# A change to a kernel

A Trainium2 kernel in raw Bass. Each change is traced through the code before it is run; then its result is given, and at the end why.

## The inputs

From the reference program:

~~~python
D_MODEL = 1024
BATCH = 1
SEQ = 512
DEPTH = 2
CTX_LEN = 256
GRID_W = 64
BLOCK = 128
WINDOW = 128
ROPE_BASE = 10000.0
EPS = 1e-6
NEG_INF = -1e30
H_A = 8
HKV_A = 2
G_A = H_A // HKV_A
HD_A = 64
SCALE_A = HD_A ** -0.5
H_B = 8
Q_LORA = 384
KV_LORA = 256
NOPE_B = 64
ROPE_B = 32
V_B = 64
SCALE_B = (NOPE_B + ROPE_B) ** -0.5
W_C = 512
CONV_K = 3
W_BRANCH = 512
IN_SIZES = (H_A * HD_A, HKV_A * HD_A, HKV_A * HD_A, W_BRANCH,
            Q_LORA, KV_LORA, ROPE_B, W_BRANCH,
            W_C, W_C, W_C, W_BRANCH,
            D_MODEL, D_MODEL, D_MODEL)
D_IN = sum(IN_SIZES)
HEAD_DIM = 64
Q_BLOCK = 128
NEG_BIG = -1e30
F_MIN = 1e-6
A_HEADS = 6
A_KV_HEADS = 2
ROPE_THETA = 10000.0
B_HEADS = 4
B_KEY_DIM = 64
B_CHUNK = 64
C_HEADS = 6
C_KV_HEADS = 2
C_BRANCHES = ((128, 1), (512, 4), (2048, 16))
D_FF = 2816
CONV_W = 3
A_W = A_HEADS * HEAD_DIM
B_W = B_HEADS * HEAD_DIM
B_K = B_HEADS * B_KEY_DIM
C_W = C_HEADS * HEAD_DIM
MIX_W = A_W + B_W + C_W
IN_W = sum(SPLITS)
def setup_inputs(seed=0):
    out = dict(first_inputs(seed))
    for name, value in second_inputs(seed + 1).items():
        if name != "x":
            out[name + "_2"] = value
    return out
def setup_inputs(seed=0):
    import zlib
    import numpy as np
    out = dict(_drawn_inputs(seed))
    spreads = {}
    factors = {'sink': 8.0,
     'g_qa': 8.0,
     'g_kva': 8.0,
     'b_ada_2': 2.681,
     'norm_g_2': 4.975,
     'a_q_norm_2': 8.0,
     'a_k_norm_2': 8.0,
     'b_out_norm_2': 8.0,
     'c_q_norm_2': 8.0,
     'c_k_norm_2': 8.0,
     'conv_b_2': 7.842}
    for name, (base, spread) in spreads.items():
        noise = np.random.default_rng([zlib.crc32(name.encode()), seed]).standard_normal(out[name].shape)
        drawn = base * np.exp(spread * noise) if base else spread * noise
        out[name] = jnp.asarray(drawn.astype(out[name].dtype))
    for name, factor in factors.items():
        out[name] = (out[name] * factor).astype(out[name].dtype)
    return out
~~~

## The kernel

This version passes the check below. Parts that the changes do not touch are left out, as marked.

~~~python
import numpy as np
import concourse.bass as bass
from concourse import mybir
from contextlib import ExitStack
F32 = mybir.dt.float32
F32R = mybir.dt.float32r
I32 = mybir.dt.int32
ALU = mybir.AluOpType
ACT = mybir.ActivationFunctionType
AX = mybir.AxisListType
P = 128
DM = 1024
KD = DM // P
SEQ = 512
CTX = 256
NT = SEQ + CTX
# ... lines 17 to 38 left out
    rows = []
# ... lines 40 to 63 left out
    for name, key, source, start, n in rows:
# ... lines 65 to 78 left out
def constants():
# ... lines 80 to 90 left out
    rows = SEQ // 64
# ... lines 92 to 101 left out
    after = np.where(k <= q, 0.0, NEG).astype(np.float32)
# ... lines 103 to 109 left out
    count = np.zeros(d.shape, np.float64)
# ... lines 111 to 133 left out
class Ledger:
    def __init__(self, known):
        self.known, self.events, self.count = known, {}, {}
    def up(self, sem, key=None):
        n = self.count[sem.name] = self.count.get(sem.name, 0) + 1
        if key is not None:
            assert (sem.name, key) not in self.events, (sem.name, key)
            self.events[sem.name, key] = n
        return sem, 1
    def at(self, sem, key):
        if sem.name.startswith("evacuated"):
            return self.events["use", key]
        return self.known[sem.name, key] if self.known else 1
    def slot(self, key):
        return self.events["slot", key]
def program(nc, D, out, known, stop=None):
    led = Ledger(known)
    up, at = led.up, led.at
    ctx = ExitStack()
    with ctx:
        BASE = 16544
        ctx.enter_context(nc.sbuf_tensor("arena", [P, int(ARENA_KB * 256)], F32))
        def place(name, shape, kb, dt=F32):
            return nc.alloc_sbuf_tensor_at(name, shape, dt, offset=BASE + int(kb * 1024))
        XT = place("XT", [P, KD, NT], 0)
# ... lines 159 to 162 left out
        OUT = place("OUT", [P, KD, NT], R0)
# ... lines 164 to 169 left out
        NRAW, NWS = 3, 2
# ... lines 171 to 174 left out
        CK = RAWK + 34
# ... lines 176 to 191 left out
        GG = place("GG", [P, KD, 2], CK); CK += .0625
# ... lines 193 to 279 left out
        EE = [place(f"EE{i}", [P, SEQ], B0 + 40 + 2 * i) for i in range(4)]
# ... lines 281 to 298 left out
        psum = [ctx.enter_context(nc.psum_tensor(f"ps{g}", [P, 1024], F32)) for g in range(4)]
        def sem(name):
            return ctx.enter_context(nc.semaphore(name))
        product_ready = sem("product_ready")
        evacuated = [sem(f"evacuated{g}") for g in range(4)]
# ... lines 304 to 312 left out
        dve_step = sem("dve_step")
# ... lines 314 to 342 left out
        def pair_probs(eng, a, l, n, h):
            key = (a, l, n, "s")
            if h == 1 and a == "a":
                eng.wait_ge(evacuated[led.slot(key)], at(evacuated[led.slot(key)], key))
            else:
                eng.wait_ge(probs_ready, at(probs_ready, (a, l, n, h)))
# ... lines 349 to 352 left out
        def weight_tiles(slot):
            return SPARE_TILES[slot] if slot in SPARE_TILES else (WH[slot], WL[slot])
        def ring_count():
            return sum(1 for u in units if u[2] and u[3] not in SPARE_TILES)
# ... lines 357 to 362 stand in the diff
            return slice(64 * (head % 2), 64 * (head % 2) + 64)
        def rope_group(head):
            return (2, 1, 3, 0)[head % 4]
        def rope_rows(head):
# ... lines 367 to 370 left out
        def vec(name, key, i=0):
            c = COLUMN[name, key] + i
            return VEC[:, c:c + 1]
        def segs(T):
            return [(0, SEQ)] if T == SEQ else [(0, SEQ), (SEQ, CTX)]
# ... lines 376 to 379 left out
        def latent_units(l):
            got = []
            for j in range(HEADS_B // 2):
                for qb in range(NTB if l == 0 else NXB):
                    keys = [(0, SEQ)] if qb < NXB else []
                    got.append((j, qb, keys + [(SEQ, CTX)]))
            return got
        def window_units(l):
            got = []
            for j in range(HEADS_A // 2):
                for qb in range(NTB if l == 0 else NXB):
                    own, after = [(SEQ, CTX)], []
                    if qb < NXB:
                        first = max(qb - 1, 0)
                        own = [(first * P, (qb - first + 1) * P), (SEQ, CTX)]
# ... lines 395 to 428 left out
        def sum_tile(chunk, v):
# ... lines 430 to 432 left out
            slot = v if chunk[0] == "mod1" else chunk[2] % 2
# ... lines 434 to 480 left out
        def _(pe):
# ... lines 482 to 484 left out
            def open_group(key, g=None):
# ... lines 486 to 491 left out
                if uses[g]:
                    pe.wait_ge(evacuated[g], uses[g])
# ... lines 494 to 496 left out
            def reserve(key, loads, spare=None, after=None):
                slot = ring_count() % NWS if spare is None else spare
# ... lines 499 to 501 left out
            def take(key, loads, spare=None, after=None):
                tiles, n_split = reserve(key, loads, spare, after)
# ... lines 504 to 720 left out
            def got(key):
                g = led.slot(key)
                pe.wait_ge(evacuated[g], at(evacuated[g], key))
# ... lines 724 to 729 left out
            def sum_tokens(tb, ps):
                pe.wait_ge(to_pe, at(to_pe, ((0, "pre"), "sq", tb)))
# ... lines 732 to 769 left out
            ins.then_inc(*up(product_ready, (0, "pre")))
# ... lines 771 to 817 left out
            def first_layer(l, first):
# ... lines 819 to 877 left out
                sum_accumulated((l, "post"), ACC, SQ, T, first)
                return first
            def outputs_by_part():
# ... lines 881 to 885 left out
                    ps = open_group((0, "o", m))
                    channels(ps, unit, KD, 0, P, MH, ML, SEQ, new=None if m else lambda k: (0, "m", k)).then_inc(
                        *up(product_ready, (0, "o", m)))
                for m in range(KD):
# ... lines 890 to 896 stand in the diff
                    channels(ps, held_units[m], KD, 0, P, MH, ML, CTX, midway=midway, tokens0=SEQ).then_inc(
                        *up(product_ready, (0, "oc", m)))
# ... lines 899 to 905 stand in the diff
                for i in range(n):
                    pe.wait_ge(act_out, at(act_out, ((l, name), "sq", i)))
                    for t0, tn in segs(T):
# ... lines 909 to 947 left out
            def latent_attention(l):
# ... lines 949 to 969 left out
                def transposes(n, h):
                    key = ("B", l, n, "s", h)
                    pe.wait_ge(evacuated[led.slot(key)], at(evacuated[led.slot(key)], key))
# ... lines 973 to 1342 left out
                    first = second_layer(l, first)
                    if stop == ("second", l):
                        break
            if stop is None:
# ... lines 1347 to 1353 stand in the diff
            for tb in range(NXB):
                ps = open_group(("outT", tb))
                for k in range(KD):
                    ins = nc.tensor.transpose(ps[:, k * P:(k + 1) * P], XT[:, k, tb * P:(tb + 1) * P], ident)
                ins.then_inc(*up(product_ready, ("outT", tb)))
        split_units = [i for i, u in enumerate(units) if u[2]]
        def w_index(key):
            n = led.events["unit", key]
            return sum(1 for i in split_units if i <= n) - 1
        @block.sync
        def _(sp):
            sp.dma_start(CONST[:, 0:2 * P], D["const1"][:, 0:2 * P]).then_inc(const_in, 16)
            for tb in range(NTB):
                src = D["x"][tb * P:(tb + 1) * P, :] if tb < NXB else D["ctx"][(tb - NXB) * P:(tb - NXB + 1) * P, :]
                sp.dma_start(XIN[:, tb, :], src).then_inc(x_in[tb], 16)
            def vector_loads(b, done):
                for used, source, start, n in VECTOR_BATCHES[b]:
                    dst = VROWS[used:used + n, b * P:(b + 1) * P]
                    if D[source].shape[1] == 64:
                        sp.dma_start(dst[:, 0:64], D[source][start:start + n, :]).then_inc(done, 16)
                        sp.dma_start(dst[:, 64:P], D[source][start:start + n, :]).then_inc(done, 16)
                    else:
                        sp.dma_start(dst, D[source][start:start + n, :]).then_inc(done, 16)
            sp.wait_ge(pool_step, 1)
            vector_loads(0, vec0_in)
            for i in range(4 * FIRST_CHUNKS):
                c, t0, k0 = i // 4, i // 2 % 2 * 512, i % 2 * 4
                src = D["w_mod"][k0 * P:(k0 + 4) * P, c * CHUNK + t0:c * CHUNK + t0 + 512]
                sp.dma_start(WMOD[:, c * KD + k0:c * KD + k0 + 4, t0:t0 + 512],
                             src.rearrange("(k p) n -> p k n", p=P)).then_inc(mod_in[i], 16)
            for n, (key, loads, split, _, _) in enumerate(units):
                if n >= NRAW:
                    if units[n - NRAW][2]:
                        sp.wait_ge(w_low, sum(1 for i in split_units if i <= n - NRAW))
                    else:
                        sp.wait_ge(mod_summed, n - NRAW + 1 - sum(1 for i in split_units if i <= n - NRAW))
                for load in loads:
# ... lines 1391 to 1393 left out
                    if source == "w_kvb_v":
                        for k in range(kt):
                            src = D["w_kvb"][row0 + k * P:row0 + (k + 1) * P, :]
                            src = src.rearrange("p (h c) -> p h c", c=P)[:, :, 64:P]
                            sp.dma_start(dst[:, k, :].rearrange("p (h c) -> p h c", c=64), src).then_inc(
                                loaded[n % NRAW], 16)
                    elif source == "w_branch_a":
                        for half in range(2):
                            src = D["w_branch"][row0 + 256 * half:row0 + 256 * half + 256, col:col + width]
                            sp.dma_start(dst[64 * half:64 * half + 64, :, :],
                                         src.rearrange("(k p) n -> p k n", p=64)).then_inc(loaded[n % NRAW], 16)
                    elif source == "w_out_2":
                        for half in range(2):
                            for k0, first in ((0, 0), (5, A_ROWS + B_ROWS)):
                                src = D[source][row0 + first + 192 * half:row0 + first + 192 * half + 192, col:col + width]
                                sp.dma_start(dst[64 * half:64 * half + 64, k0:k0 + 3, :],
                                             src.rearrange("(k p) n -> p k n", p=64)).then_inc(loaded[n % NRAW], 16)
                        src = D[source][row0 + A_ROWS:row0 + A_ROWS + B_ROWS, col:col + width]
                        sp.dma_start(dst[:, 3:5, :], src.rearrange("(k p) n -> p k n", p=P)).then_inc(loaded[n % NRAW], 16)
                    else:
                        src = D[source][row0:row0 + kt * P, :].rearrange("(k p) n -> p k n", p=P)
                        sp.dma_start(dst, src[:, :, col:col + width]).then_inc(loaded[n % NRAW], 16)
                if n == NRAW - 1:
                    for b in range(1, len(VECTOR_BATCHES)):
                        vector_loads(b, vec_in)
                    sp.dma_start(SINK[:, :], D["sink"].to_broadcast([P, DEPTH * HEADS_A])).then_inc(rope_in, 16)
# ... lines 1420 to 1431 stand in the diff
                if key[0] == "2" and key[2:] == ("wout", 0):
                    l = key[1]
                    sp.wait_ge(product_ready, led.events[product_ready.name, ("2", l, "pv", 3)])
                    sp.dma_start(CBIAS[:, :], D["bias"][:, :]).then_inc(bias_in, 16)
            for tb in range(NXB):
                sp.wait_ge(act_out, at(act_out, ("outT", tb)))
                sp.dma_start(out[tb * P:(tb + 1) * P, :], XOUT[:, tb, :]).then_inc(out_done, 16)
            sp.wait_ge(out_done, 16 * NXB)
        raw_count = {}
        for n, (key, loads, split, _, _) in enumerate(units):
            raw_count[n] = 16 * n_dmas(loads) + (raw_count[n - NRAW] if n >= NRAW else 0)
        def make_ahead(eng, emit):
            done = [0]
            def ahead(key, by=1):
                upto = min(w_index(key) + by, len(split_units) - 1)
                while done[0] <= upto:
                    emit(done[0])
                    done[0] += 1
            return ahead
        @block.scalar
        def _(act):
            A = nc.scalar.activation
            def split_weights(s):
                n = split_units[s]
                act.wait_ge(loaded[n % NRAW], raw_count[n])
                if last_in_slot(n) is not None:
                    act.wait_ge(product_ready, led.events["unit_used", last_in_slot(n)])
# ... lines 1459 to 1463 left out
            def ready(key):
                act.wait_ge(product_ready, at(product_ready, key))
                return psum[led.slot(key)]
            def freed(key):
                return up(evacuated[led.slot(key)], key)
            def value_is_there(n_key, source=None):
                if source:
                    act.wait_ge(evacuated[led.slot(source)], at(evacuated[led.slot(source)], source))
                else:
                    act.wait_ge(split_value, at(split_value, n_key))
# ... lines 1474 to 1483 left out
            def square(key, i, x, sq, T, summed_by):
                if i >= 2 and summed_by == "PE":
                    act.wait_ge(product_ready, at(product_ready, (key, "sq", i - 2)))
                elif i >= 2 and summed_by == "tiles":
                    if i < WIDE + 1:
                        act.wait_ge(product_ready, at(product_ready, (key, "sq", i - 2)))
                elif i >= 2:
                    act.wait_ge(dve_step, at(dve_step, (key, "add", i - 2)))
                return A(sq[i % 2][:, 0:T], x, ACT.Square)
            def square_part(key, i, x, t0, tn, added):
                if i >= 2:
                    act.wait_ge(added, at(added, (key, "add", i - 2)))
                A(SQ[i % 2][:, t0:t0 + tn], x, ACT.Square).then_inc(*up(act_out, (key, "sq", i)))
            def root_blocks(key, blocks):
                ps = ready(key)
                b0, b1 = blocks[0], blocks[-1] + 1
                A(RCOL[:, b0:b1], ps[:, b0:b1], ACT.Sqrt, bias=epsb[:, 0:1], scale=1.0 / DM).then_inc(*freed(key))
# ... lines 1501 to 1511 left out
            for tb in range(NTB):
                ps = ready(("xT", tb))
                A(XT[:, :, tb * P:(tb + 1) * P], ps[:, :].rearrange("p (k t) -> p k t", t=P), ACT.Copy).then_inc(
                    *freed(("xT", tb)))
            value_is_there(None, ("vec", 0))
            act.wait_ge(dve_step, at(dve_step, "zeros"))
# ... lines 1518 to 1522 left out
            act.wait_ge(dve_step, at(dve_step, "lb_max"))
            A(LB[:, 8:16], LB[:, 0:8], ACT.Exp).then_inc(*up(act_out, "lb_exp"))
            def latent_attention(l):
                us, parts = latent_units(l), window_sums(l)
                N = len(us)
                for n in range(N + 3):
# ... lines 1529 to 1545 left out
                    for o, (j, t0, tn, last) in enumerate(parts):
                        if last == n - 3:
                            act.wait_ge(product_ready, at(product_ready, ("B", l, last, "o")))
                            A(YUB[:, j, t0:t0 + tn], psum[3][:, 512 * (o % 2):512 * (o % 2) + tn], ACT.Copy).then_inc(
                                *(freed(("B", l, "sums")) if o == len(parts) - 1 else up(act_out, ("B", l, "sums", o))))
            def window_attention(l):
                us, parts = window_units(l), window_sums(l)
                N = len(us)
                for n in range(N + 3):
# ... lines 1555 to 1561 left out
                    if n < N:
                        keys = window_keys(us[n])
                        for h in range(2):
                            key = ("A", l, n, "s", h)
                            act.wait_ge(evacuated[led.slot(key)], at(evacuated[led.slot(key)], key))
# ... lines 1567 to 1571 left out
                    for o, (j, t0, tn, last) in enumerate(parts):
                        if last == n - 3:
                            act.wait_ge(product_ready, at(product_ready, ("A", l, last, "o")))
                            A(YUA[:, j, t0:t0 + tn], psum[3][:, 512 * (o % 2):512 * (o % 2) + tn], ACT.Copy).then_inc(
# ... lines 1576 to 1582 left out
            def z_high(l, b, j, T):
# ... lines 1584 to 1586 left out
                if j >= 2:
                    value_is_there((l, "y", b, j - 2))
# ... lines 1589 to 1592 left out
            def gates(l, b, T):
                for m0 in range(0, KD, 2):
                    ahead((l, "wb", b, m0))
                    for m in (m0, m0 + 1):
# ... lines 1597 to 1599 left out
                        if m >= 2:
                            old = (l, "br", b, m - 2)
                            act.wait_ge(evacuated[led.slot(old)], at(evacuated[led.slot(old)], old))
# ... lines 1603 to 1607 left out
            def first_layer(l):
                T = tokens(l)
                if l == 0:
                    ahead((l, "qlb", 0))
                    for k in range(KD):
                        high_shifted((l, "h", k), HH[:, k, :], NT, lambda s: MOD1[l][:, k, s:s + 1])
                for j in range(3):
                    key = (l, "qlb", j)
                    ahead(key, 1 if j else 2)
# ... lines 1617 to 1622 stand in the diff
                        root_blocks((0, "postc"), (4, 5))
                    if l and j == 3:
                        root_blocks((l, "prec"), (4, 5))
                        ahead(key)
                        for k in range(KD):
                            high_shifted((l, "hc", k), HH[:, k, :], NT, lambda s: MOD1[l][:, k, s:s + 1],
                                         ((l, "prec"), "rows") if k == KD - 1 else None, [(1, SEQ, CTX)])
                    ahead(key)
                    ps = ready(key)
# ... lines 1632 to 1642 stand in the diff
                    ahead(key)
                    ps = ready(key)
                    A(QLRAW[:, 3 + j, :], ps[:, 0:NT], ACT.Copy).then_inc(*freed(key))
                    if j == 0:
                        root((l, "qlb"), T, 384, RSTD)
                    act.wait_ge(evacuated[led.slot(key)], at(evacuated[led.slot(key)], key))
# ... lines 1649 to 1703 left out
                for j in range(4):
# ... lines 1705 to 1707 left out
                    if j:
                        act.wait_ge(evacuated[led.slot((l, "uc", j - 1))],
                                    at(evacuated[led.slot((l, "uc", j - 1))], (l, "uc", j - 1)))
# ... lines 1711 to 1715 left out
                for m in range(KD):
# ... lines 1717 to 1721 left out
                    square((l, "post"), m, ps[:, 0:SEQ], SQ, SEQ, "DVE").then_inc(*up(act_out, ((l, "post"), "sq", m)))
                    A(OUT[:, m, 0:SEQ], ps[:, 0:SEQ], ACT.Copy).then_inc(*freed(key))
                if l:
                    root_columns((l, "post"), T, DM)
                    ahead(("2", 0) + FIRST_UNITS[0])
                else:
                    outputs_by_part()
# ... lines 1729 to 1738 stand in the diff
                                 ((1, "pre"), "rows") if k == KD - 1 else None)
                root_blocks((0, "post"), (0, 1, 2, 3))
                context(0)
                ahead((1, "qlb", 0), 0)
# ... lines 1743 to 1767 stand in the diff
                    break
            def square2(l, i, k, wait, summed_by):
                key = ("2", l, "n", i)
                wait(k)
                square(key, k, XT[:, k, 0:SEQ], SQ2, SEQ, summed_by).then_inc(*up(act_out, (key, "sq", k)))
            def late_shift(norm):
                _, l, _, i = norm
                act.wait_ge(dve_step, at(dve_step, (norm, "scale")))
                A(SHIFT2[:, :, 0], MOD2[l][:, 24 * i:24 * i + KD], ACT.Copy).then_inc(*up(act_out, (norm, "shift")))
            def late_high(norm, k):
                A(HH2[:, k, :], XT[:, k, 0:SEQ], ACT.Copy, scale=SC[:, k:k + 1]).then_inc(*up(act_out, (norm, "hi", k)))
# ... lines 1779 to 1801 left out
            def head_root(l, c0, c1, scale, eps):
                for a in ("a", "c"):
                    for j in range(4):
                        c = head_columns(a, j)
                        if c0 <= c.start and c.stop <= c1:
                            value_is_there(None, ("2", l, a, j, "sum"))
# ... lines 1808 to 1824 left out
            def pair_attention(l, a):
                N = len(PAIRS)
                for n in range(N + 3):
# ... lines 1828 to 1834 left out
                    if n < N:
                        key = (a, l, n, "s")
                        for h in range(2):
                            if a == "c" and h == 1:
                                act.wait_ge(evacuated[led.slot(key)], at(evacuated[led.slot(key)], key))
# ... lines 1840 to 1902 left out
            def exponentials(l, s):
                t, d, i = ITEMS[s]
                n = 2 * d + t
                tiles = [EE[e] for e in e_tiles(s)]
# ... lines 1907 to 1912 left out
                if is_cross(s):
                    A(tiles[0][:, :], PREF(n), ACT.Exp).then_inc(*up(act_out))
                    A(tiles[1][:, :], dd, ACT.Exp, scale=-1.0).then_inc(*up(act_out))
                    A(EX[:, n, 0:4], SMALL[:, 16 + 4 * n:20 + 4 * n], ACT.Exp).then_inc(*up(act_out, ("2", l, "ee", s)))
                elif i == 0:
                    sign = 1.0 if d == 0 else -1.0
                    A(tiles[0][:, :], dd, ACT.Exp, scale=sign).then_inc(*up(act_out))
                    A(tiles[1][:, :], dd, ACT.Exp, scale=-sign).then_inc(*up(act_out, ("2", l, "ee", s)))
                else:
                    half = LEVELS[i]
                    dd, e = (x.rearrange("p (b w) -> p b w", w=2 * half) for x in (dd, tiles[0][:, :]))
# ... lines 1924 to 1926 left out
            def recurrence(l):
# ... lines 1928 to 1953 left out
                for t in range(2):
                    value_is_there(None, ("2", l, "pv", 2 * t + 1))
                    A(OSQ[t][:, :], OSUM[t], ACT.Square).then_inc(*up(act_out, ("2", l, "b", t, "sq")))
            def second_layer(l):
                if l == 0:
# ... lines 1959 to 1965 stand in the diff
                pair_attention(l, "a")
                pair_attention(l, "c")
                for j in range(3):
                    high(("2", l, "mix", "c", j), XH2[:, 5 + j, :], SEQ, ("2", l, "cyN", j))
                late_shift(("2", l, "n", 1))
                for m in range(KD):
# ... lines 1972 to 1974 left out
                    square2(l, 1, m, lambda k: value_is_there(None, ("2", l, "out", k)), "DVE")
# ... lines 1976 to 1978 left out
                for j in range(KF):
# ... lines 1980 to 1994 left out
                    if j:
                        value_is_there(None, ("2", l, "up", j, 0))
                    else:
                        act.wait_ge(dve_step, at(dve_step, (("2", l, "up", j, 0), "taps")))
# ... lines 1999 to 2002 left out
                for m in range(KD):
                    for i in range(3):
                        ahead(("2", l, "down", m, i))
                    if l + 1 < DEPTH:
                        if m == KD - 1:
                            load_root()
                        square2(l + 1, 0, m, lambda k: value_is_there(None, ("2", l, "down", k)), "DVE")
# ... lines 2010 to 2021 left out
        def _(pool):
            def split_weights(s):
                n = split_units[s]
                pool.wait_ge(w_high, s + 1)
                if last_in_slot(n) is not None:
                    pool.wait_ge(product_ready, led.events["unit_used", last_in_slot(n)])
# ... lines 2028 to 2040 left out
            def gates(l, b, T):
                for m0 in range(0, KD, 2):
                    ahead((l, "wb", b, m0))
                    ahead((l, f"g{b}", m0))
                    ahead((l, f"g{b}", m0 + 1), 2 if b == 2 else 1)
                    if b == 2:
                        for m in (m0, m0 + 1):
# ... lines 2048 to 2055 stand in the diff
                    ahead((l, "kvlb", j))
                for j in range(3):
                    low((l, "qn", j), QNL[:, j, 0:T], QNH[:, j, 0:T], T)
                ahead((l, "krb", 0))
# ... lines 2060 to 2067 left out
                for t in range(2):
                    pool.wait_ge(w_low, led.count[w_low.name])
                    for head in range(4 * t, 4 * t + 4):
                        nc.gpsimd.memset(QS[empty_rows(head), head, 0:T], 0.0).then_inc(
                            *up(pool_out, (l, "empty", t) if head % 4 == 3 else None))
                        pool.wait_ge(pool_out, led.count[pool_out.name])
# ... lines 2074 to 2088 left out
                if l == 0:
                    ahead((1, "qlb", 0), 0)
                    key = (1, "pre")
                    for i in range(1, KD - 1):
# ... lines 2093 to 2097 left out
                        pool.wait_ge(pool_step, led.count[pool_step.name])
# ... lines 2099 to 2144 left out
        def _(dve):
# ... lines 2146 to 2151 left out
            def own(key):
                dve.wait_ge(evacuated[led.slot(key)], at(evacuated[led.slot(key)], key))
            def step(ins, key=None):
                s, _ = up(dve_step, key)
                ins.then_inc(s, 1)
                dve.wait_ge(s, led.count[s.name])
            def value(key):
                n = splits[0]
                splits[0] += 1
                led.events["split", key] = n
                split_n[n] = key
                if n >= 2:
                    done = low_done(split_n[n - 2])
                    dve.wait_ge(done, sum(1 for i in range(n - 1) if low_done(split_n[i]) is done))
# ... lines 2166 to 2168 left out
            def add_square(key, i, n, acc, sq, T):
                dve.wait_ge(act_out, at(act_out, (key, "sq", i)))
                ins = V.tensor_tensor(acc[:, 0:T], sq[0][:, 0:T] if i == 1 else acc[:, 0:T], sq[i % 2][:, 0:T], ALU.add)
                if i < n - 2:
                    if i == 1:
                        led.events[dve_step.name, (key, "add", 0)] = led.count[dve_step.name] + 1
                    step(ins, (key, "add", i))
                else:
                    ins.then_inc(*up(to_pe, key))
                    dve.wait_ge(to_pe, led.count[to_pe.name])
            def add_part(key, i, t0, tn):
                dve.wait_ge(act_out, at(act_out, (key, "sq", i)))
                if i == 1:
                    led.events[dve_step.name, (key, "add", 0)] = led.count[dve_step.name] + 1
                into = ACC[:, t0:t0 + tn]
                step(V.tensor_tensor(into, SQ[0][:, t0:t0 + tn] if i == 1 else into, SQ[i % 2][:, t0:t0 + tn], ALU.add),
                     (key, "add", i))
# ... lines 2186 to 2189 left out
            def pre_gains(l):
                g_pre = VEC[:, COLUMN["g_pre", l]:COLUMN["g_pre", l] + KD]
                for s in range(2):
# ... lines 2193 to 2206 stand in the diff
            def inverse_root(key, rstd, T):
                own(key)
                step(V.reciprocal(rstd[:, 0:T], rstd[:, 0:T]))
            def apply_norm(keys, x, scale, shift, rstd, H, L, T, rows=None, spans=None):
# ... lines 2211 to 2221 left out
                for k in range(KD):
# ... lines 2223 to 2229 left out
                    else:
                        ins.then_inc(*valued(keys[k]))
                        dve.wait_ge(split_value, led.count[split_value.name])
# ... lines 2233 to 2272 left out
            def modulation_rows(rows):
                for chunk, k in rows:
# ... lines 2275 to 2278 left out
                    for v, vector in enumerate(vectors_of(chunk)):
                        total, c = sum_tile(chunk, v), CS[:, KD * vector + k:KD * vector + k + 1]
                        done = up(mod_summed, key) if v == len(vectors_of(chunk)) - 1 else up(dve_step)
                        if k == 0:
                            V.tensor_scalar(total, row, c, None, ALU.mult).then_inc(*done)
                        else:
                            V.scalar_tensor_tensor(total, row, c, total, ALU.mult, ALU.add).then_inc(*done)
                    dve.wait_ge(dve_step, led.count[dve_step.name])
                    dve.wait_ge(mod_summed, led.count[mod_summed.name])
# ... lines 2288 to 2314 left out
            def rotate(key, x, cos, sin, temp, done):
# ... lines 2316 to 2319 left out
                V.tensor_tensor(x, x, temp[:, :], ALU.add).then_inc(*up(to_pe, done))
                dve.wait_ge(to_pe, led.count[to_pe.name])
# ... lines 2322 to 2324 left out
            def rotate_q(l, t, T):
# ... lines 2326 to 2336 left out
                dve.wait_ge(to_pe, led.count[to_pe.name])
# ... lines 2338 to 2341 left out
            def pair_gate(l, b, j, T):
# ... lines 2343 to 2352 left out
                dve.wait_ge(split_value, led.count[split_value.name])
# ... lines 2354 to 2443 left out
            def first_layer(l):
                T = tokens(l)
                scale, shift = lambda k, s: SCG[:, k, s:s + 1], lambda k, s: MOD1[l][:, k, s:s + 1]
                if l == 0:
                    first_modulation()
                    pre_gains(0)
                    apply_norm([(l, "h", k) for k in range(KD)], XT, scale, shift, RSTD, HH, HL, NT)
                    keep_vectors(1, len(VECTOR_BATCHES))
                    dve.wait_ge(rope_in, 48)
# ... lines 2453 to 2458 stand in the diff
                        update(0, k, "oc", "xc", 1, SEQ, CTX, ((0, "postc"), "rows"))
                        if 2 <= k < KD - 1:
                            add_part((l, "prec"), k - 1, SEQ, CTX)
                    inverse_blocks((l, "prec"), (4, 5))
                    apply_norm([(l, "hc", k) for k in range(KD)], XT, scale, shift, None, HH, HL, NT,
                               ((l, "prec"), "rows"), [(1, SEQ, CTX)])
                inverse_root((l, "qlb"), RSTD, T)
                rotate_a(l, 0)
                for j in range(3):
                    own((l, "qlb", j))
# ... lines 2469 to 2472 left out
                dve.wait_ge(split_value, led.count[split_value.name])
# ... lines 2474 to 2482 left out
                dve.wait_ge(split_value, led.count[split_value.name])
# ... lines 2484 to 2503 left out
                for j in range(4):
# ... lines 2505 to 2510 left out
                    spans = [(0, SEQ, 1)] + ([(SEQ, CTX, SEQ + 3)] if T == NT else [])
# ... lines 2512 to 2532 left out
                    dve.wait_ge(split_value, led.count[split_value.name])
                g_post = VEC[:, COLUMN["g_post", l]:COLUMN["g_post", l] + KD]
                for s in range(2):
                    step(V.tensor_tensor(GG[:, :, s], MOD1[l][:, 2 * KD:3 * KD, s], g_post, ALU.mult))
                gates(l, 2, T)
                if l == 0:
                    pre_gains(1)
                    for m in range(1, KD - 1):
                        add_part((l, "post"), m, 0, SEQ)
                    inverse_blocks((l, "post"), (0, 1, 2, 3))
                else:
                    for m in range(1, KD - 1):
                        add_square((l, "post"), m, KD, ACC, SQ, T)
                    inverse_columns((l, "post"), T)
                rows = ((l, "post"), "rows")
# ... lines 2548 to 2555 stand in the diff
                    break
            def late_scale(norm):
                _, l, _, i = norm
# ... lines 2559 to 2564 left out
            def late_low(norm, k):
                dve.wait_ge(act_out, at(act_out, (norm, "hi", k)))
                V.scalar_tensor_tensor(HL2[:, k, :], XT[:, k, 0:SEQ], SC[:, k:k + 1], HH2[:, k, :].bitcast(F32),
                                       ALU.mult, ALU.subtract).then_inc(*up(first_low, (norm, "first", k)))
            def late_value(norm, key, n):
# ... lines 2570 to 2575 left out
                dve.wait_ge(to_act, led.count[to_act.name])
            def norm2(l, i):
# ... lines 2578 to 2590 left out
                apply_norm([("2", l, "h", i, k) for k in range(KD)], XT, lambda k, s: SC[:, k:k + 1],
# ... lines 2592 to 2596 left out
            def turn2(l, j):
# ... lines 2598 to 2606 left out
                dve.wait_ge(to_pe, led.count[to_pe.name])
            def beside_attention(l, a, n):
# ... lines 2609 to 2613 left out
                elif a == "a" and n in SPREADS:
                    b, j = SPREADS[n]
                    dve.wait_ge(product_ready, at(product_ready, ("2", l, b, j, "spread")))
                    ps, done = spread_place(n), ("2", l, "spread_used", n)
                    if b == "c":
                        own(("2", l, "cq", j))
                        x = QN2["c"][:, j, :]
                        V.tensor_tensor(x, x, ps, ALU.mult).then_inc(*up(to_pe, done))
                    else:
                        key = ("2", l, "mix", "b", j)
                        gv = value(key)
                        V.scalar_tensor_tensor(OSUM[j], OSUM[j], vec("b_out_norm_2", l), ps, ALU.mult,
                                               ALU.mult).then_inc(*up(to_pe, done))
                        dve.wait_ge(to_pe, led.count[to_pe.name])
# ... lines 2628 to 2678 left out
            def decayed(l, s):
# ... lines 2680 to 2685 left out
                tiles = [EE[e] for e in e_tiles(s)]
                V.tensor_tensor(QP[lv % 2][:, :], QH[:, t, :], tiles[0][:, :], ALU.mult).then_inc(*up(to_pe))
                V.tensor_tensor(KP[lv % 2][:, :], KK[:, n, :], tiles[-1][:, :], ALU.mult).then_inc(
# ... lines 2689 to 2702 left out
            def cross_operands(l, s):
# ... lines 2704 to 2708 left out
                tiles = [EE[e] for e in e_tiles(s)]
# ... lines 2710 to 2718 left out
                dve.wait_ge(to_pe, led.count[to_pe.name])
# ... lines 2720 to 2725 left out
            def recurrence(l):
# ... lines 2727 to 2729 left out
                for n in (0, 2, 1, 3):
# ... lines 2731 to 2738 left out
                    dve.wait_ge(to_act, led.count[to_act.name])
# ... lines 2740 to 2776 left out
            def second_layer(l):
# ... lines 2778 to 2802 left out
                for j in range(KF):
# ... lines 2804 to 2824 left out
                    dve.wait_ge(split_value, led.count[split_value.name])
# ... lines 2826 to 2878 left out
~~~

## The check

Each version is built for the chip and then run in the instruction-level simulator with its race detector on. The run must end, and the outputs must be finite and agree with the reference within bounds. A version can fail by a data race, a semaphore race, a deadlock, NaN or inf, wrong values, a read of memory that it has not written, or a refusal by the build. The simulator fills memory that was never written with NaN and refuses most reads of bytes that still belong to an earlier tile.

## Change 1, to the kernel above

~~~diff
--- before.py
+++ after.py
@@ -357,6 +357,12 @@
         def last_in_slot(n):
             before = [u[0] for u in units[:n] if u[2] and u[3] == units[n][3]]
             return before[-1] if before else None
+        def updated_tile(eng, l, k, context=False):
+            rows = ((l, "postc" if context else "post"), "rows")
+            if k == KD - 1:
+                eng.wait_ge(evacuated[led.slot(rows)], at(evacuated[led.slot(rows)], rows))
+            else:
+                eng.wait_ge(dve_step, at(dve_step, (l, "xc" if context else "x", k)))
         def latent_probs(l, n, h):
             return PRS[probs_slot[l]][h] if n % 2 else GV[h]
         def nope_rows(head):
@@ -890,7 +896,7 @@
                     midway = None
                     if m == 0:
                         midway = lambda: block_sums((0, "post"), dve_step, (7,), (0, 1, 2, 3))
-                    if m == 6:
+                    if m == 5:
                         held[0] = None
                         midway = lambda: block_sums((1, "pre"), pool_step, (7,), (0, 1, 2, 3))
                     ps = open_group((0, "oc", m))
@@ -899,7 +905,7 @@
                     given_back((0, "wo", m))
                     if m == 0:
                         block_spread((0, "post"), (0, 1, 2, 3))
-                    if m == 6:
+                    if m == 5:
                         block_spread((1, "pre"), (0, 1, 2, 3))
             def latent_sum(l, name, n, T):
                 ps = open_group((l, name))
@@ -1347,7 +1353,7 @@
                 for m in range(KD):
                     got(("2", DEPTH - 1, "down", m))
             elif stop[0] == "first":
-                pe.wait_ge(dve_step, at(dve_step, (stop[1], "x", KD - 1)))
+                updated_tile(pe, stop[1], KD - 1)
             else:
                 for m in range(KD):
                     got(("2", stop[1], "down", m))
@@ -1420,12 +1426,12 @@
                     sp.dma_start(ROPE[:, :], D["const1"][:, 7 * P:7 * P + 4 * SEQ]).then_inc(rope_in, 16)
                     sp.dma_start(CONST[:, 2 * P:7 * P], D["const1"][:, 2 * P:7 * P]).then_inc(rope_in, 16)
                 if key == ("2", 0, "bfb", 0):
-                    sp.wait_ge(dve_step, at(dve_step, (1, "x", KD - 1)))
+                    updated_tile(sp, 1, KD - 1)
                     sp.dma_start(ROPE[:, 0:2 * SEQ], D["const2"][:, :]).then_inc(const2_in, 16)
                 if key[0] == "2" and key[2:] == ("bff", 1):
                     l = key[1]
                     if l == 0:
-                        sp.wait_ge(dve_step, at(dve_step, (1, "x", KD - 1)))
+                        updated_tile(sp, 1, KD - 1)
                     else:
                         sp.wait_ge(product_ready, led.events[product_ready.name, ("2", 0, "down", KD - 1, 2)])
                     sp.dma_start(HMASK[:, :], D["masks"][:, :]).then_inc(masks_in, 16)
@@ -1617,6 +1623,8 @@
                     ps = ready(key)
                     A(SQM[j][:, 0:T], ps[:, 0:T], ACT.Square).then_inc(*up(act_out, ((l, "qlb"), "sq", j)))
                     A(QLRAW[:, j, 0:T], ps[:, 0:T], ACT.Copy).then_inc(*freed(key))
+                    if j < 2:
+                        ahead(key, 3)
                 for j in range(4):
                     key = (l, "qa", j)
                     if l and j == 0:
@@ -1632,11 +1640,11 @@
                     A(QA[:, j, 0:T], ps[:, 0:T], ACT.Copy, scale=0.125).then_inc(*freed(key))
                     if l and j == 0:
                         for k in range(KD // 2):
-                            act.wait_ge(dve_step, at(dve_step, (0, "xc", k)))
+                            updated_tile(act, 0, k, True)
                             square_part((l, "prec"), k, XT[:, k, SEQ:NT], SEQ, CTX, dve_step)
                     if l and j == 1:
                         for k in range(KD // 2, KD):
-                            act.wait_ge(dve_step, at(dve_step, (0, "xc", k)))
+                            updated_tile(act, 0, k, True)
                             square_part((l, "prec"), k, XT[:, k, SEQ:NT], SEQ, CTX, dve_step)
                 for j in range(2):
                     key = (l, "kvlb", j)
@@ -1729,10 +1737,9 @@
             def outputs_by_part():
                 def context(m):
                     ps = ready((0, "oc", m))
-                    square_part((0, "postc"), m, ps[:, 0:CTX], SEQ, CTX, dve_step)
                     A(OUT[:, m, SEQ:NT], ps[:, 0:CTX], ACT.Copy).then_inc(*freed((0, "oc", m)))
                 def updated(k):
-                    act.wait_ge(dve_step, at(dve_step, (0, "x", k)))
+                    updated_tile(act, 0, k)
                     square_part((1, "pre"), k, XT[:, k, 0:SEQ], 0, SEQ, pool_step)
                 def shifted(k):
                     high_shifted((1, "h", k), HH[:, k, :], SEQ, lambda s: MOD1[1][:, k, s:s + 1],
@@ -1743,25 +1750,29 @@
                 updated(0)
                 context(1)
                 updated(1)
-                ahead((1, "qlb", 1), 0)
                 updated(2)
                 context(2)
                 updated(3)
+                ahead((1, "qlb", 1), 0)
                 context(3)
                 updated(4)
                 updated(5)
                 context(4)
                 updated(6)
                 updated(7)
+                root_blocks((1, "pre"), (0, 1, 2, 3))
                 context(5)
-                root_blocks((1, "pre"), (0, 1, 2, 3))
                 ahead((1, "qlb", 2), 0)
+                shifted(0)
                 context(6)
-                shifted(0)
-                shifted(1)
+                for k in range(1, 4):
+                    shifted(k)
                 context(7)
-                for k in range(2, KD):
+                for k in range(4, KD):
                     shifted(k)
+                for m in range(KD):
+                    value_is_there(None, (0, "oc", m))
+                    square_part((0, "postc"), m, OUT[:, m, SEQ:NT], SEQ, CTX, dve_step)
             for l in range(DEPTH):
                 first_layer(l)
                 if stop == ("first", l):
@@ -1959,7 +1970,7 @@
                     for k in range(KD):
                         if k == KD - 1:
                             keep_wide(("2", l, "n", 0), RSTD2, SEQ)
-                        square2(l, 0, k, lambda k: act.wait_ge(dve_step, at(dve_step, (1, "x", k))), "tiles")
+                        square2(l, 0, k, lambda k: updated_tile(act, 1, k), "tiles")
                 norm2(l, 0)
                 recurrence(l)
                 ahead(("2", l, "wout", 0))
@@ -2048,8 +2059,7 @@
                             low((l, "m", m), ML[:, m, 0:T], MH[:, m, 0:T], T)
             def first_layer(l):
                 T = tokens(l)
-                for j in range(3):
-                    ahead((l, "qlb", j))
+                ahead((l, "qlb", 2), 0)
                 for j in range(4):
                     ahead((l, "qa", j))
                 for j in range(2):
@@ -2193,14 +2203,15 @@
                     step(V.scalar_tensor_tensor(SCG[:, :, s], MOD1[l][:, KD:2 * KD, s], 1.0, g_pre, ALU.add, ALU.mult))
             def update(l, m, name, done, s, t0, tn, rows):
                 own((l, name, m))
-                o, x = OUT[:, m, t0:t0 + tn], XT[:, m, t0:t0 + tn]
-                ins = V.scalar_tensor_tensor(o, o, GG[:, m, s:s + 1], psum[led.slot(rows)][:, 0:tn], ALU.mult, ALU.mult)
+                o, x, ps = OUT[:, m, t0:t0 + tn], XT[:, m, t0:t0 + tn], psum[led.slot(rows)]
+                scaled = ps[:, 512:512 + tn]
+                step(V.scalar_tensor_tensor(scaled, o, GG[:, m, s:s + 1], ps[:, 0:tn], ALU.mult, ALU.mult))
+                ins = V.tensor_tensor(x, x, scaled, ALU.add)
                 if m < KD - 1:
-                    step(ins)
+                    step(ins, (l, done, m))
                 else:
                     ins.then_inc(*freed(rows))
                     own(rows)
-                step(V.tensor_tensor(x, x, o, ALU.add), (l, done, m))
             def inverse_columns(key, T):
                 own(key)
                 V.reciprocal(RCOL[:, 0:T // P], RCOL[:, 0:T // P]).then_inc(*up(to_pe, (key, "rows")))
@@ -2453,6 +2464,8 @@
                 else:
                     inverse_blocks((l, "pre"), (0, 1, 2, 3))
                     apply_norm([(l, "h", k) for k in range(KD)], XT, scale, shift, None, HH, HL, SEQ, ((l, "pre"), "rows"))
+                    for i in range(1, 6):
+                        add_part((0, "postc"), i, SEQ, CTX)
                     inverse_blocks((0, "postc"), (4, 5))
                     ready(((0, "postc"), "rows"))
                     for k in range(KD):
@@ -2548,8 +2561,6 @@
                 ready(rows)
                 for m in range(KD):
                     update(l, m, "o", "x", 0, 0, SEQ, rows)
-                    for i in ((), (1,), (), (2,), (), (3,), (), (4, 5))[m] if l == 0 else ():
-                        add_part((l, "postc"), i, SEQ, CTX)
             for l in range(DEPTH):
                 first_layer(l)
                 if stop == ("first", l):
~~~

### Trace

1. The hunks in order.
 - `updated_tile` is added. For k=7 it waits on the `evacuated` semaphore of the rows group, otherwise on `dve_step`.
 - PE moves `held[0] = None`, the `(1,"pre")` block sums and their spread from oc 6 to oc 5.
 - The PE stop path and two SP waits take the new helper.
 - ACT gains `ahead(key, 3)` after qlb 0 and qlb 1, and its waits on `xc` change.
 - `context` loses its square. The ACT order of contexts, updates and shifts changes, and the eight postc squares now read `OUT[:, m, 512:768]` at the end.
 - `square2` takes the helper. Pool's three qlb `ahead` calls become one.
 - `update` writes its product to PSUM columns 512.. of the rows slot and adds it to XT.
 - The DVE postc adds move behind layer 1's `apply_norm`.

2. `updated_tile`, k=7. The new `update` puts `ins.then_inc(*freed(rows))` on the addition into XT, followed by `own(rows)`. `at` returns `events["use", key]`, the use number of that slot, and each use is freed once. An `evacuated[g]` value of that use therefore means XT tile 7 is written. Tiles 0 to 6 carry `(l, done, m)` through `step`, so those `dve_step` keys exist. The keys `(l,"x",7)` and `(l,"xc",7)` disappear. Printed users were the PE stop path, the two SP waits, ACT `updated`, the prec squares and `square2`, and all six are converted. A user in omitted lines cannot be checked.

3. Legality and banks in `update`. `psum` tensors are [P,1024] fp32, which is 4096 bytes or two banks. Rows are read at columns 0:512, bank one. The product goes to 512:1024 (post) or 512:768 (postc), bank two. The first instruction has one PSUM input (`ps[:, 0:tn]`) and the SBUF input `o`; the second has SBUF `x` and PSUM `scaled`. The Trainium skill (PSUM) allows at most one PSUM tensor input per Vector instruction and 4-byte writes, and both hold. In-engine read after write needs a wait or an explicit drain; `step` waits after the product. At m=0 to m=6 the addition is stepped as well, so the next product does not overwrite bytes still being read. At m=7 `own(rows)` closes it.

4. Can PE write bank two meanwhile? The slot goes to another group only after `pe.wait_ge(evacuated[g], uses[g])`, and it is freed by the last addition, not by the product as before. Both banks stay owned until the last read.

5. The move to oc 5, tested for a cycle. PE opens oc 5, perhaps on the post rows slot, which needs DVE update 7. That needs `own((0,"o",7))`, an ACT copy done before `outputs_by_part`, and nothing later from ACT. The midway sum needs pre square 7 and Pool's additions to 6. ACT order is context(4), updated(6), updated(7), root_blocks, context(5), so square 7 is issued before any need for oc 5's result. Squares k>=2 wait on Pool's addition k-2. Pool reaches its additions after `ahead((1,"qlb",0),0)`, and ACT splits that unit before updated(0). No cycle.

6. The sum's reader: `root_blocks((1,"pre"))` waits for PE's midway product, while oc 0 to oc 4 are already evacuated. After oc 5 PE spreads, needing DVE's `inverse_blocks((1,"pre"))`, the first DVE work of layer 1. ACT then does context(5), shifted(0), context(6), shifted 1 to 3, context(7), shifted 4 to 7. Shifted(0) needs the spread, which PE issues before oc 6. With four slots, oc 6 and oc 7 fall on slots whose users are evacuated by context(5) at the latest. The exact rotation is left out, but no such user waits for a later ACT instruction.

7. The postc squares. `value_is_there(None, (0,"oc",m))` takes the source branch and waits for the ACT copy that filled `OUT[:, m, 512:768]`. Does anything overwrite OUT first? The old kernel also read OUT's context part in the layer 1 oc updates, which come later, and the new `update` no longer writes it. The data are live.

8. Square and add pairing. m=0 and 1 go to SQ[0] and SQ[1]. Square 2 waits for add 0, whose event is the number of add 1, so both tiles have been read. Square 6 waits for add 4, square 7 for add 5. DVE runs `range(1, 6)`, giving 1 to 5; the old tuple `((), (1,), (), (2,), (), (3,), (), (4, 5))` also ended at 5. Tiles 6 and 7 remain for PE as before. DVE reaches these adds after `apply_norm`, whose last ACT partner is shifted(7), issued before the squares. Columns 512:768 do not meet Pool's pre squares in 0:512. The closing order for the later prec squares is the ACT `root_blocks((0,"postc"))`, after PE read SQ and ACC.

9. ACT `ahead(key, 3)`. After qlb 0 it may split qlb0+3, whose ring slot of two was last held by qlb 0. It waits for PE to finish qlb 0. PE needs no ACT work after qlb 0's copy for that: ACT has already waited for qlb 0's product in `ready(key)`. After qlb 1 it waits for qlb 1's product, which `ready(key)` has already waited for. Pool's low splits come in the same order.

10. Loading for that look-ahead. Four weights from qlb 0, the raw slot depends on the unit three earlier, qlb 1 if adjacent, whose low split Pool does. In layer 0 the old ACT already needed such loads before `root((0,"qlb"))`, on which DVE's `inverse_root` waits. In layer 1 a non-split unit placed there would need DVE sums before `root_blocks((0,"postc"))`; the unit list is left out, and nothing printed shows one.

11. Pool. Old calls ended at qlb2+1, and the next call, for qa 0, reaches qa0+1 anyway. No Pool work lies between, so the emission order is unchanged. Moving ACT's `ahead((1,"qlb",1),0)` later leaves it behind context(2), with no PE reader before layer 1.

12. Weighing. The arithmetic is x plus the same product, without the overwrite of OUT. The riskiest new access is the product in bank two of the rows slot, closed by `freed(rows)` on the final addition. The residual doubt is a hang from an omitted rotation or unit order in steps 6 and 10. The forecast is a pass.

Verdict before the run: it passes the check (chance of passing: 80 in 100).

### Result

The version passed the check. It also gave the right result on a Trainium2 chip.

## Why change 1 passed

A near version deadlocked:

~~~text
DeadlockException: Deadlock detected!
simulate(): machine quiescent with 41 timeline(s) still parked — deadlock:
  core 0 I-18252: parked on SemWait { wait: SyncWait { sync_type: semaphore, id: 109, ant_name: Some("w_low"), wait_mode: sem_ge_imm, wait_value: Some(89), wait_reg: None }, receive_overhead_ns: 0 }
  core 0 I-20184: parked on SemWait { wait: SyncWait { sync_type: semaphore, id: 116, ant_name: Some("dve_step"), wait_mode: sem_ge_imm, wait_value: Some(151), wait_reg: None }, receive_overhead_ns: 4 }
[cut]
~~~

From that version to this one (the hunks that bear on the fault; 4 others are left out):

~~~diff
--- before.py
+++ after.py
@@ -358,4 +358,10 @@
             before = [u[0] for u in units[:n] if u[2] and u[3] == units[n][3]]
             return before[-1] if before else None
+        def updated_tile(eng, l, k, context=False):
+            rows = ((l, "postc" if context else "post"), "rows")
+            if k == KD - 1:
+                eng.wait_ge(evacuated[led.slot(rows)], at(evacuated[led.slot(rows)], rows))
+            else:
+                eng.wait_ge(dve_step, at(dve_step, (l, "xc" if context else "x", k)))
         def latent_probs(l, n, h):
             return PRS[probs_slot[l]][h] if n % 2 else GV[h]
@@ -1734,5 +1740,5 @@
                     A(OUT[:, m, SEQ:NT], ps[:, 0:CTX], ACT.Copy).then_inc(*freed((0, "oc", m)))
                 def updated(k):
-                    act.wait_ge(dve_step, at(dve_step, (0, "x", k)))
+                    updated_tile(act, 0, k)
                     square_part((1, "pre"), k, XT[:, k, 0:SEQ], 0, SEQ, pool_step)
                 def shifted(k):
@@ -2207,5 +2213,4 @@
                     ins.then_inc(*freed(rows))
                     own(rows)
-                    led.events[dve_step.name, (l, done, m)] = led.count[dve_step.name] + 1
             def inverse_columns(key, T):
                 own(key)
~~~

The easiest break was the announcement of the eighth updated tile. In the new `update` the last addition carries `ins.then_inc(*freed(rows))` and no `dve_step` increment. `updated_tile` therefore waits, for `k == KD - 1`, on `evacuated[led.slot(rows)]` at the use number of that slot, which that very addition raises.

The near version kept waits on `dve_step` for tile 7 and set `led.events[dve_step.name, (l, done, m)] = led.count[dve_step.name] + 1`, which names the next `dve_step` increment, made by some later DVE instruction. In layer 0 ACT's `updated(7)` then waits for DVE work of layer 1. DVE stands first at `inverse_blocks((1, "pre"), (0, 1, 2, 3))`, which needs PE's sums, and those need ACT's square of tile 7. That is a cycle.

The message shows one instruction parked on `dve_step` at 151 and one on `w_low` at 89. Likely the first is ACT at that wait and the second a consequence; the message names no engine or source line. The body of `inverse_blocks` is left out. The rule comes from the code: a wait must name an increment that does not depend on what the waiter does after that wait.

The trace in hindsight. Step 2 decided it: the `evacuated` value of that use means "XT tile 7 is written", and the six users that can reach tile 7 are converted. Step 5 followed the ACT, PE, DVE and Pool order around square 7.

One clause of step 5 is false: DVE's post update 7 does need later ACT work, namely `root_blocks((0, "post"), (0, 1, 2, 3))` inside `outputs_by_part`, because the rows come from it. That call stands before `context(0)`, so the conclusion that there is no cycle holds.

The claim in step 6 about the slots of oc 6 and oc 7 rests on the left-out rotation. Step 8's remaining tiles rest on left-out block sums, and step 10 on the left-out unit order. The passing run settles the hang doubts of steps 6 and 10 and step 2's doubt about hidden users for this build. Step 12 ranks the PSUM product as riskiest; the near run puts the trouble at the tile 7 wait, which step 2 had covered.

To carry over. When a change moves the last increment of a loop to another semaphore, check that every wait for that last item names the increment on the producing instruction, and not a later one that itself depends on what the waiter does after that wait.
